# A change to a kernel

A Trainium2 kernel in raw Bass. Each change is traced through the code before it is run; then its result is given, and at the end why.

## The inputs

From the reference program:

~~~python
D_MODEL = 1024
BATCH = 1
SEQ = 256
DEPTH = 2
FOX_HEADS = 8
FOX_HEAD_DIM = 64
FOX_WIDTH = FOX_HEADS * FOX_HEAD_DIM
MLA_HEADS = 8
MLA_NOPE_DIM = 64
MLA_ROPE_DIM = 32
MLA_V_DIM = 64
MLA_WIDTH = MLA_HEADS * MLA_V_DIM
D_MIX = FOX_WIDTH + MLA_WIDTH
Q_LORA_RANK = 256
KV_LORA_RANK = 128
ROPE_THETA = 10000.0
IN_WIDTH = 3 * FOX_WIDTH + FOX_HEADS + Q_LORA_RANK + KV_LORA_RANK + MLA_ROPE_DIM
Q_BLOCK = 128
N_GROUPS = 8
EXPERTS_PER_GROUP = 4
N_EXPERTS = N_GROUPS * EXPERTS_PER_GROUP
TOP_K_IN_GROUP = 2
D_EXPERT = 256
EXPERT_BLOCK = 128
NORM_EPS = 1e-6
MIX_WIDTH = D_MODEL // 2
RET_HEAD_DIM = 128
RET_HEADS = MIX_WIDTH // RET_HEAD_DIM
RET_CHUNK = 128
ROPE_BASE = 10000.0
RWKV_HEAD_DIM = 64
RWKV_HEADS = MIX_WIDTH // RWKV_HEAD_DIM
DECAY_LORA = 64
AAA_LORA = 64
GATE_LORA = 128
CONV_WIDTH = 3
N_BRANCHES = 3
RET_COLS = 4 * MIX_WIDTH
RWKV_COLS = 3 * MIX_WIDTH + DECAY_LORA + AAA_LORA + GATE_LORA
CONV_COLS = 3 * MIX_WIDTH
N_GROUPS_2 = 4
TOP_K = 2
def setup_inputs(seed=0):
    out = dict(first_inputs(seed))
    for name, value in second_inputs(seed + 1).items():
        if name != "x":
            out[name + "_2"] = value
    return out
def setup_inputs(seed=0):
    import zlib
    import numpy as np
    out = dict(_drawn_inputs(seed))
    spreads = {}
    factors = {'q_norm': 2.889,
     'norm1_g_2': 3.206,
     'norm2_g_2': 3.994,
     'final_norm_g_2': 8.601,
     'b_ada_2': 2.672,
     'b_gate_2': 8.0,
     'ret_gn_g_2': 8.0,
     'rwkv_k_k_2': 17.804,
     'rwkv_gn_g_2': 29.979,
     'b_router_group_2': 22.755,
     'b_router_expert_2': 7.081}
    for name, (base, spread) in spreads.items():
        noise = np.random.default_rng([zlib.crc32(name.encode()), seed]).standard_normal(out[name].shape)
        drawn = base * np.exp(spread * noise) if base else spread * noise
        out[name] = __import__('jax').numpy.asarray(drawn.astype(out[name].dtype))
    for name, factor in factors.items():
        out[name] = (out[name] * factor).astype(out[name].dtype)
    return out
~~~

## The kernel

This version passes the check below. Parts that the changes do not touch are left out, as marked.

~~~python
from contextlib import ExitStack
import numpy as np
import concourse.bass as bass
from concourse import mybir
F32 = mybir.dt.float32
I32 = mybir.dt.int32
ALU = mybir.AluOpType
ACT = mybir.ActivationFunctionType
AX = mybir.AxisListType.X
P = 128
L = 2
T = 256
TT = T // P
D = 1024
KT = D // P
HEADS = 8
HD = 64
NOPE, ROPE = 64, 32
QKD = NOPE + ROPE
QR, KVR = 256, 128
REST = HEADS + QR + KVR + ROPE
# ... lines 22 to 24 left out
MW = 512
MT = MW // P
RH = 4
CH = 32
NCH = P // CH
EPS, HEPS, REPS = 1e-6, 1e-5, 64e-5
BIG = 1e30
RING = 6
SLOT = 4096
UQ_N, UKV_N = HEADS * QKD, HEADS * 2 * HD
CONST = {}
def constants():
# ... lines 37 to 56 left out
    scale = np.float32(P ** -0.5)
# ... lines 58 to 90 left out
ADA_CHUNKS, ADA_P1, ADA_HEADS = 12, 4, 2
MOE1 = 6
def build(nc, dram, out):
    ctx = ExitStack()
    with ctx:
# ... lines 96 to 98 left out
        def sem(name):
            s = owners[-1].enter_context(nc.semaphore(name))
            layer_sems.append(s)
            return s
        def step(eng, s):
            count = [0]
            def run(ins):
                count[0] += 1
                ins.then_inc(s, 1)
                eng.wait_ge(s, count[0])
            return run
        ring = sb("ring", [P, RING, SLOT])
        hT = sb("hT", [P, KT, T])
        xnT = sb("xnT", [P, KT, T])
# ... lines 113 to 115 left out
        row = sb("row", [1, 64])
        small = sb("small", [P, SMALL1])
        rope_tab = sb("rope_tab", [P, 2, TT, ROPE // 2])
# ... lines 119 to 125 left out
        spare = sb("spare", [P, 2])
        root_tok = sb("root_tok", [P, TT])[:, :]
        pc = sb("pc", [P, MT, TT * NCH])
        bank = [ctx.enter_context(nc.psum_tensor(f"bank{i}", [P, 512], F32)) for i in range(8)]
        def K(name, n=P):
            a, b = CONST[name]
            return cst[0:n, a:b]
        def V1(name):
            a, b = VEC1[name]
            return vec[:, a:b]
# ... lines 136 to 141 left out
        def ar(at, *shape, n=P):
            size = int(np.prod(shape))
            v = arena[0:n, at:at + size]
            if len(shape) == 2:
                v = v.rearrange("p (a b) -> p a b", a=shape[0])
            if len(shape) == 3:
                v = v.rearrange("p (a b c) -> p a b c", a=shape[0], b=shape[1])
            return v
        sets = [dict(loaded=[sem(f"w_loaded{i}_{s}") for s in range(RING)], used=sem(f"w_used{i}"), vec_in=sem(f"vec_in{i}")) for i in range(2)]
        turn = [0]
# ... lines 152 to 154 left out
        def w_loaded(s):
            return sets[turn[0]]["loaded"][s]
        def w_used():
            return sets[turn[0]]["used"]
        def load(sp, n, src, width=SLOT):
            if n >= RING:
                sp.wait_ge(w_used(), n - RING + 1)
            sp.dma_start(ring[:, place(n), 0:width], src).then_inc(w_loaded(n % RING), 16)
        def load_early(sp, n, at, src, width=SLOT):
            sp.dma_start(ring[:, at, 0:width], src).then_inc(sets[1 - turn[0]]["loaded"][n], 16)
        def arrived(pe, n):
            pe.wait_ge(w_loaded(n % RING), 16 * (n // RING + 1))
        def chunk(n, kt, width):
            return ring[:, place(n), 0:kt * width].rearrange("p (k w) -> p k w", k=kt)
        def vectors_early(sp, model, l, i):
            vec_in = sets[i]["vec_in"]
            if model == 1:
                parts = ((vec[:, 0:N1], "vec1"), (row[:, 0:HEADS], "row1"), (small[:], "small1"))
            else:
                parts = ((vec[:, 0:N2], "vec2"), (row[:, 0:R2_N], "row2"), (small[:, 0:SMALL2], "small2"))
            for dest, name in parts:
# ... lines 176 to 182 stand in the diff
            return [sem(f"ada_in{i}") for i in range(2)], sem("ada_used")
        def ada_load(sp, sems, l, ch, i, places):
            ada_in, ada_used = sems
            if i >= 2:
                sp.wait_ge(ada_used, i - 1)
            sp.dma_start(ar(places[i % 2], SLOT), dram["w_ada2"][l, ch]).then_inc(ada_in[i % 2], 16)
        def ada_dots(dve, sems, l, ch, i, places, c, js=range(4)):
            ada_in, ada_used = sems
            if js[0] == 0:
                dve.wait_ge(ada_in[i % 2], 16 * (i // 2 + 1))
            for j in js:
                w = ar(places[i % 2] + D * j, D)
                last = nc.vector.scalar_tensor_tensor(w, w, 1.0, c, ALU.mult, ALU.mult,
                                                      accum_out=mod_sums[:, l, 4 * ch + j:4 * ch + j + 1])
            if j == 3:
                last.then_inc(ada_used, 1)
        ang = ar(800, 2, TT, 80)
        ang2 = ar(1200, 2, TT, 80)
        half = (ROPE // 2, P // 2)
        c_loaded = sem("c_loaded")
        def sines(act, c_ready):
            for w, tab in enumerate((rope_tab, ret_tab)):
# ... lines 205 to 207 left out
            nc.scalar.activation(c_all, c_all, ACT.Silu).then_inc(c_ready, 1)
        def setup():
            in_loaded, x_loaded, cst_loaded = sem("in_loaded"), sem("x_loaded"), sem("cst_loaded")
            sums = norm_sems("n1a0")
            s_dve = sem("setup_dve")
# ... lines 213 to 217 left out
            with nc.Block() as block:
                @block.sync
                def _(sp):
                    sp.dma_start(hT[:], dram["x"]).then_inc(x_loaded, 16)
                    sp.dma_start(cst[:], dram["consts"]).then_inc(cst_loaded, 16)
                    sp.dma_start(pos_i[:, 0:TT], dram["positions"]).then_inc(in_loaded, 16)
                    sp.dma_start(pos_i[:, TT:2 * TT], dram["positions_2"]).then_inc(in_loaded, 16)
                    vectors_early(sp, 1, 0, 0)
                    sp.dma_start(c_all, dram["c_row"]).then_inc(c_loaded, 16)
                    sp.dma_start(vecg[:], dram["vecg"]).then_inc(c_loaded, 16)
                    for n, (src, width) in enumerate(first_chunks(1, 0)[0:4]):
                        load(sp, n, src, width)
# ... lines 230 to 259 left out
                def _(pe):
                    pe.wait_ge(cst_loaded, 16)
                    norm_sums(pe, sums, bank[0])
                @block.scalar
                def _(act):
                    act.wait_ge(x_loaded, 16)
                    norm_squares(act, sums, bank[0], known=True)
        sq, rstd = ar(11000, KT, T), ar(11000 + KT * T, T)
# ... lines 268 to 270 left out
        def norm_squares(act, sems, b, known=False, order=range(4)):
            added, sq_ready, sum_ready, root_ready = sems
# ... lines 273 to 278 left out
            nc.scalar.activation(rstd, b[:, 0:T], ACT.Ln, scale=1.0 / D, bias=EPS).then_inc(root_ready, 1)
            act.wait_ge(root_ready, 1)
            nc.scalar.activation(rstd, rstd, ACT.Exp, scale=-0.5).then_inc(root_ready, 1)
        def norm_sums(pe, sems, b, order=range(4)):
            added, sq_ready, sum_ready, root_ready = sems
            for i, q in enumerate(order):
                pe.wait_ge(sq_ready, i + 1)
                for k in (2 * q, 2 * q + 1):
                    last = nc.tensor.matmul(b[:, 0:T], K("ones"), sq[:, k, :], start=k == 2 * order[0], stop=i == 3 and k % 2 == 1)
            last.then_inc(sum_ready, 1)
        def norm_scale(dve, scaled, gain, dest):
            for k in range(KT):
                last = nc.vector.scalar_tensor_tensor(dest[:, k, :], hT[:, k, :], gain[:, k:k + 1], rstd, ALU.mult, ALU.mult)
                if scaled is not None:
                    last.then_inc(scaled, 1)
        def norm_shift(act, scaled, shifted, shift):
            for k in range(KT):
                act.wait_ge(scaled, k + 1)
                nc.scalar.activation(xnT[:, k, :], xnT[:, k, :], ACT.Identity, bias=shift[:, k:k + 1]).then_inc(shifted, 1)
        def route_squares(act, sems, sq, nr):
            added, sq_ready, sum_ready, root_ready, sq_added = sems
            nc.scalar.preload_act_table(ACT.Sqrt)
            for q in range(3):
                act.wait_ge(added, 2 * q + 2)
                nc.scalar.activation(sq[:, 2 * q:2 * q + 2, :], hT[:, 2 * q:2 * q + 2, :], ACT.Square).then_inc(sq_ready, 1)
            for d in range(6, KT):
                act.wait_ge(added, d + 1)
                nc.scalar.activation(sq[:, d, :], hT[:, d, :], ACT.Square).then_inc(sq_ready, 1)
            act.wait_ge(sum_ready, 1)
            nc.scalar.activation(root_tok, bank[4][:, 2 * nr:2 * nr + TT], ACT.Sqrt, scale=1.0 / D, bias=EPS).then_inc(root_ready, 1)
        def route_sums(pe, sems, w, nr, ds, first):
            added, sq_ready, sum_ready, root_ready, sq_added = sems
# ... lines 311 to 315 left out
        def route_squares_sum(pe, sems, sq, nr, d):
            added, sq_ready, sum_ready, root_ready, sq_added = sems
            if d == 0:
                pe.wait_ge(sq_added, 3)
            else:
                pe.wait_ge(sq_ready, d - 2)
            for t in range(TT):
                last = nc.tensor.matmul(bank[4][:, 2 * nr + t:2 * nr + t + 1], sq[:, d, P * t:P * t + P], K("ones")[:, 0:1], start=False, stop=d == KT - 1, skip_group_check=True)
            if d == KT - 1:
                last.then_inc(sum_ready, 1)
        def route_squares_add(dve, sems, sq, q):
# ... lines 327 to 330 left out
            nc.vector.tensor_tensor(sq[:, 0:2, :], sq[:, 0:2, :], sq[:, 2 * q:2 * q + 2, :], ALU.add).then_inc(sq_added, 1)
            if q == 2:
                dve.wait_ge(sq_added, 2)
                nc.vector.tensor_tensor(sq[:, 0, :], sq[:, 0, :], sq[:, 1, :], ALU.add).then_inc(sq_added, 1)
        def route_root(dve, sems):
            added, sq_ready, sum_ready, root_ready, sq_added = sems
            dve.wait_ge(root_ready, 1)
            nc.vector.reciprocal(root_tok, root_tok)
        fqT, fkT = ar(0, 4, T), ar(1024, 4, T)
        fv = ar(2048, TT, MW)
        rest = ar(3072, TT, REST)
        latn = ar(3920, TT, QR + KVR)
        cqT, ckvT = ar(4688, 2, T), ar(5200, T)
        qS = ar(5456, TT, HEADS * QKD).rearrange("p t (h d) -> p t h d", d=QKD)
        kS = ar(6992, TT, HEADS * QKD).rearrange("p t (h d) -> p t h d", d=QKD)
        vS = ar(8528, TT, MW)
        qmT, kmT = ar(9552, HEADS, T, n=QKD), ar(11600, HEADS, T, n=QKD)
        mixT = ar(13648, KT, T)
        lf = ar(15696, TT, HEADS)
        uq = small[:, 0:2 * UQ_N].rearrange("p (k n) -> p k n", k=2)
        ukv = small[:, 2 * UQ_N:2 * UQ_N + UKV_N]
# ... lines 352 to 364 stand in the diff
                            load(sp, n, *first_chunks(1, 0)[n])
                    for n in range(MOE1, MOE1 + 4):
# ... lines 367 to 520 stand in the diff
            COLS = P + T
            decay_in, decay_made, decay_ready, pick_ready, scores_ready, z_ready, top_ready, e_ready, r_ready, p_ready, p_turned, pT_ready, out_ready, out_taken = (
                sem(f"att_{n}") for n in ("decayin", "decaymade", "decay", "pick", "scores", "z", "top", "e", "r", "p", "turned", "pT", "out", "taken"))
            order = list(range(HEADS, NH)) + list(range(HEADS))
            zb = [ar(3072 + 384 * i, COLS) for i in range(6)]
            pT = [ar(5456 + 384 * i, COLS) for i in range(4)]
            pick = ar(7000, HEADS // 2, P)
            lfx = ar(7512, TT, P)
            decay = ar(7768, T)
            score_bank = [bank[i] for i in (0, 1, 6, 7)]
            top = [ar(15712 + 2 * i, 2) for i in range(2)]
            tot = [ar(15716 + 2 * i, 2) for i in range(2)]
            rec = [ar(15720 + 2 * i, 2) for i in range(2)]
            parts = ((0, P), (P, COLS))
            scale = (HD ** -0.5, QKD ** -0.5)
            def part(h):
                return slice(HD * (h % 2), HD * (h % 2) + HD)
            def v_of(h, t):
                return (fv if h < HEADS else vS)[:, t, HD * (h % HEADS):HD * (h % HEADS) + HD]
            with nc.Block() as block:
                @block.tensor
                def _(pe):
                    def scores(i):
# ... lines 544 to 546 left out
                        if order[2 * i] >= HEADS:
                            for n in pair:
                                h, o = order[n] - HEADS, score_bank[n % 4]
                                for t, (a, b) in enumerate(parts):
                                    last = nc.tensor.matmul(o[:, a:b], qmT[:, h, P * t:P * t + P], kmT[:, h, 0:b - a], start=True, stop=True)
# ... lines 552 to 571 left out
                    def turn(i):
                        for n in (2 * i, 2 * i + 1):
                            pe.wait_ge(p_ready, 2 * n + 2)
                            if n >= 2:
                                pe.wait_ge(pT_ready, n - 1)
                            for k in range(3):
                                last = nc.tensor.transpose(bank[2 + n % 2][:, P * k:P * k + P], zb[n % 6][:, P * k:P * k + P], K("ident"))
                            last.then_inc(p_turned, 1)
# ... lines 580 to 604 left out
                def _(pool):
                    nc.gpsimd.memset(lfx, 0.0).then_inc(decay_in, 1)
                    nc.gpsimd.tensor_tensor(pick, K("ones").unsqueeze(1).broadcast_to([P, HEADS // 2, P]), K("pair").unsqueeze(2).broadcast_to([P, HEADS // 2, P]),
                                            ALU.mult).then_inc(pick_ready, 1)
                    for n in range(NH):
                        pool.wait_ge(r_ready, n + 1)
                        for t, (a, b) in enumerate(parts):
                            z = zb[n % 6][:, a:b]
                            nc.gpsimd.tensor_tensor(z, z, rec[n % 2][:, t:t + 1].broadcast_to([P, b - a]), ALU.mult).then_inc(p_ready, 1)
# ... lines 614 to 649 left out
                def _(act):
                    def exps(n):
                        act.wait_ge(top_ready, n + 1)
                        for t, (a, b) in enumerate(parts):
                            nc.scalar.activation(zb[n % 6][:, a:b], zb[n % 6][:, a:b], ACT.Exp, bias=top[n % 2][:, t:t + 1],
                                                 accum_out=tot[n % 2][:, t:t + 1]).then_inc(e_ready, 1)
                    def to_sbuf(n):
                        act.wait_ge(p_turned, n + 1)
                        if n >= 4:
                            act.wait_ge(out_ready, n // 2 - 1)
                        nc.scalar.copy(pT[n % 4], bank[2 + n % 2][:, 0:COLS]).then_inc(pT_ready, 1)
# ... lines 661 to 669 left out
        def head_rms_out(l, ada, extra_in):
            sq_ready, sums_ready, log_ready, rstd_ready, mix_ready, proj_ready = (
                sem(f"mix_{n}") for n in ("sq", "sums", "log", "rstd", "ready", "proj"))
            norms = norm_sems("n1b") + (sem("n1b_sqadded"),)
            heads = ar(4096, KT, T)
            places = (0, 6144)
            out_bank = lambda j: bank[(5, 6, 7, 1, 2, 3, 0, 5)[j]]
            nr1 = NG1 + NE
            sq = ar(4096, KT, T)
# ... lines 679 to 681 left out
                def _(sp):
                    for i in range(ADA_HEADS):
                        ada_load(sp, ada, 0, L * ADA_P1 + ADA_HEADS * l + i, ADA_P1 + i, places)
                    sp.dma_start(extra[3], dram["w_exp1"][l, 6 + EXTRA1 - 1]).then_inc(extra_in, 16)
                    for n in range(MOE1 + 4, MOE1 + 6):
                        load(sp, n, moe1_chunk(l, n))
                @block.scalar
                def _(act):
                    nc.scalar.preload_act_table_set("natural_log_exp_and_others")
                    for b in range(4):
                        act.wait_ge(sums_ready, b + 1)
                        nc.scalar.activation(heads[:, 2 * b:2 * b + 2, :], bank[b][:, :].rearrange("p (a t) -> p a t", a=2), ACT.Ln, scale=1.0 / HD, bias=EPS).then_inc(log_ready, 1)
                        act.wait_ge(log_ready, b + 1)
                        nc.scalar.activation(heads[:, 2 * b:2 * b + 2, :], heads[:, 2 * b:2 * b + 2, :], ACT.Exp, scale=-0.5).then_inc(rstd_ready, 1)
                    route_squares(act, norms, sq, nr1)
# ... lines 697 to 779 left out
        def project2(l):
            half_made, taken, mixed_in, scaled, shifted, s_dve = (sem(f"p2_{n}") for n in ("half", "taken", "mixed", "scaled", "shifted", "dve"))
            rot_ready, turned, tr_ready, s_made, st_ready, o_made, o_taken = (sem(f"ret_{n}") for n in ("rot", "turned", "tr", "s", "st", "o", "taken"))
            mean_made, flat_ready, sq_ready, var_made, log_ready, rstd_ready = (sem(f"nret_{n}") for n in ("mean", "flat", "sq", "var", "log", "rstd"))
            low_shifted, low_ready, lora_made, w_ready, a_ready, g_ready, kk_ready, kk_sq, ss_made, ms_ready, kk_log, kn_ready = (
                sem(f"wkv_{n}") for n in ("lowsh", "low", "lora", "w", "a", "g", "kk", "kksq", "ss", "ms", "kklog", "kn"))
            ex_in, cum_ready, rk_ready, rk_made, bonus_ready, q_ready, ends_in, tok_turned = (
# ... lines 787 to 824 left out
                def _(sp):
                    for n in range(RING, MERGE + RING):
                        load2(sp, l, n)
# ... lines 828 to 855 left out
                                last = nc.tensor.transpose(bank[4 + i][:, P * h:P * h + P], x[:, P * h:P * h + P], K("ident"))
# ... lines 857 to 861 left out
                            last = nc.tensor.transpose(bank[4][:, P * h:P * h + P], qd[:, h, :], K("ident"))
# ... lines 863 to 885 left out
                            nc.tensor.matmul(bank[6 + i][:, :], K("ones"), y_ret[:, 2 * i:2 * i + 2, :], start=True, stop=True).then_inc(mean_made, 1)
# ... lines 887 to 889 left out
                            nc.tensor.matmul(bank[4 + i][:, :], K("ones"), nsq[:, 2 * i:2 * i + 2, :], start=True, stop=True).then_inc(var_made, 1)
# ... lines 891 to 913 left out
                                last = nc.tensor.transpose(bank[4 + b][:, P * j:P * j + P], x, K("ident"))
# ... lines 915 to 1006 left out
                def _(pool):
                    by_chunk = lambda x: x.rearrange("p j (c s) -> p j c s", s=CH)
                    ends = pc[:].unsqueeze(3).broadcast_to([P, MT, TT * NCH, CH])
                    pool.wait_ge(bonus_ready, 2)
                    pool.wait_ge(ends_in, 1)
                    nc.gpsimd.tensor_tensor(by_chunk(b_end), by_chunk(bT), ends, ALU.mult)
                    pool.wait_ge(ends_in, 2)
                    nc.gpsimd.tensor_tensor(by_chunk(k_end), by_chunk(kdT), ends, ALU.mult)
# ... lines 1015 to 1124 left out
                sem(f"chn_{n}") for n in ("turned", "tokact", "tokdve", "gsin", "gtmade", "gs", "next", "state", "rs", "yset", "ymade"))
# ... lines 1126 to 1188 left out
                                last = nc.tensor.transpose(bank[(3, 7)[t]][:, P * j:P * j + P], x[:, j, P * t:P * t + P], K("ident"))
# ... lines 1190 to 1222 left out
                                last = nc.tensor.transpose(bank[4 * t + w][:, P * j:P * j + P], fin[t][:, j, P * w:P * w + P], K("ident"))
# ... lines 1224 to 1331 left out
                def _(pool):
                    unit = K("unit")
                    pool.wait_ge(k_pairs, 2)
                    for c in range(NCH):
                        g = Gs[0][c].rearrange("p t (i m) -> p t i m", i=2)
                        ends_c = pc[:, :, c].rearrange("p (t i) -> p t i", t=2).unsqueeze(3).broadcast_to([P, 2, 2, HD])
                        nc.gpsimd.tensor_tensor(g, unit.unsqueeze(1).unsqueeze(1).broadcast_to([P, 2, 2, HD]), ends_c, ALU.mult).then_inc(gs_in, 1)
                    ends_1 = pc[:, :, NCH:NN].rearrange("p q c -> p c q").unsqueeze(3).broadcast_to([P, NCH, 4, HD])
                    nc.gpsimd.tensor_tensor(ar(1024, NCH, 4, HD), unit.unsqueeze(1).unsqueeze(1).broadcast_to([P, NCH, 4, HD]), ends_1, ALU.mult).then_inc(gs_in, 1)
# ... lines 1341 to 1539 left out
                def _(sp):
                    for e in (0, 1, 3):
                        sp.dma_start(extra[e], dram["w_exp2"][l, 12 - EXTRA2 + e]).then_inc(extra_in, 16)
                    for n in range(MOE2 + 4, MOE2 + RING):
                        load2(sp, l, n)
# ... lines 1545 to 1564 left out
                            nc.tensor.matmul(o, K("ones", 1), row[0:1, 0:R2_N], start=True, stop=False, skip_group_check=True)
                            pe.wait_ge(wr_ready, 1)
                            for k in range(KT):
                                last = nc.tensor.matmul(o, K("ones"), wr_shift[:, k, :], start=False, stop=k == KT - 1, skip_group_check=True)
# ... lines 1569 to 1575 left out
                def _(act):
                    route_squares(act, norms, sq, R2_N)
# ... lines 1578 to 1610 left out
        def moe(tag, feed, n0, f, extra_in, early, ng, gain, shift, gate_col, after):
# ... lines 1612 to 1629 left out
            def ar(o, *shape, n=P):
                size = int(np.prod(shape))
                v = (arena[0:n, o:o + size] if shared else small[0:n, o - at + SMALL2:o - at + SMALL2 + size])
                if len(shape) == 2:
                    v = v.rearrange("p (a b) -> p a b", a=shape[0])
                return v
# ... lines 1636 to 1658 left out
            with nc.Block() as block:
# ... lines 1660 to 1702 left out
                                last = nc.tensor.transpose(bank[(6, 7, 0, 1)[2 * t + i]][:, P * k:P * k + P], hT[:, 4 * i + k, P * t:P * t + P], K("ident"))
# ... lines 1704 to 1710 left out
                    nc.tensor.matmul(o[:, NE:2 * NE], K("ones"), sel[:, 0, :], start=True, stop=False)
                    nc.tensor.matmul(o[:, NE:2 * NE], tri[:, T + P:2 * T], sel[:, 1, :], start=False, stop=True)
                    for t in range(TT):
                        last = nc.tensor.matmul(o[:, 2 * NE:3 * NE], K("ones"), sel[:, t, :], start=t == 0, stop=t == TT - 1)
# ... lines 1715 to 1730 left out
                        nc.tensor.matmul(bank[b][:, 0:1], K("ones"), K("zeros"), start=True, stop=False, skip_group_check=True)
# ... lines 1732 to 1773 left out
                            last = nc.tensor.transpose(gate_bank[:, P * j:P * j + P], hid[:, P * j:P * j + P], K("ident"))
# ... lines 1775 to 1777 left out
                            last = nc.tensor.transpose(y0_bank[:, P * t:P * t + P], gw[:, t, :], K("ident"))
# ... lines 1779 to 1858 left out
                def _(dve):
# ... lines 1860 to 1917 left out
                    then(nc.vector.tensor_tensor_scan(cum, K("ones")[:, 0:NQ], rounds, 0.0, ALU.mult, ALU.add))
# ... lines 1919 to 1934 left out
                    def item(it, more):
# ... lines 1936 to 1955 left out
                        nc.vector.tensor_copy(Yw[:, 0:MW], y0_bank[:, :]).then_inc(y0_taken, 1)
# ... lines 1957 to 1969 left out
        def next_layer(last_used):
# ... lines 1971 to 1976 left out
                def _(sp):
                    for a, b in zip(firsts, lasts):
                        sp.sem_clear(range(a, b + 1))
            turn[0] = 1 - turn[0]
            base[0] = place(last_used)
        def final_norm1():
            norms = norm_sems("nf")
            with nc.Block() as block:
                @block.scalar
                def _(act):
                    norm_squares(act, norms, bank[0])
                @block.tensor
                def _(pe):
                    norm_sums(pe, norms, bank[0])
                @block.vector
                def _(dve):
                    norm_scale(dve, norms[0], VG("final_norm"), hT)
        def store():
            scaled, stored = sem("nf2_scaled"), sem("out_stored")
            with nc.Block() as block:
                @block.vector
                def _(dve):
                    norm_scale(dve, scaled, VG("final_norm_g_2"), hT)
                @block.sync
                def _(sp):
                    for i in range(4):
                        sp.wait_ge(scaled, 2 * i + 2)
                        sp.dma_start(out[:, 2 * i:2 * i + 2, :], hT[:, 2 * i:2 * i + 2, :]).then_inc(stored, 16)
                    sp.wait_ge(stored, 64)
        setup()
        for l in range(L):
            with ExitStack() as stack:
                owners.append(stack)
# ... lines 2010 to 2017 stand in the diff
                moe("e1", lambda q, n: dram["w_exp1"][l, 6 * q + n], MOE1, F1, extra_in, (2,), NG1, gains[:, 1, :], None, None, (1, 1) if l + 1 < L else (2, 0))
                next_layer(MOE1)
                owners.pop()
        final_norm1()
        for l in range(L):
            with ExitStack() as stack:
                owners.append(stack)
                layer_sems.clear()
                project2(l)
                rwkv_solve()
                merge(l)
                extra_in = sem("extra_in")
                project_out2(l, extra_in)
                moe("e2", lambda q, n: dram["w_exp2"][l, q * 12 + n], MOE2, F2, extra_in, (0, 1, 3), NG2, gains[:, 1, :], mod[:, 24:32], mod[:, 40:48], (2, l + 1) if l + 1 < L else None)
# ... lines 2032 to 2041 left out
def in_chunks(w, width=MW):
    k, n = w.shape[-2:]
    w = w.reshape(*w.shape[:-1], n // width, width)
# ... lines 2045 to 2052 left out
def layouts(i):
# ... lines 2054 to 2062 left out
    a["w_rest1"] = tiled(w_in[:, :, 3 * MW:])
# ... lines 2064 to 2069 left out
    ada = i["w_ada_2"].reshape(L, D, -1, 4, P)
# ... lines 2071 to 2082 left out
def kernel(**inputs):
# ... lines 2084 to 2087 left out
    dram = {n: nc.dram_tensor(f"in_{n}", a.shape, mybir.dt.from_np(a.dtype), kind="ExternalInput").ap() for n, a in arrays.items()}
# ... lines 2089 to 2093 left out
~~~

## The check

Each version is built for the chip and then run in the instruction-level simulator with its race detector on. The run must end, and the outputs must be finite and agree with the reference within bounds. A version can fail by a data race, a semaphore race, a deadlock, NaN or inf, wrong values, a read of memory that it has not written, or a refusal by the build. The simulator fills memory that was never written with NaN and refuses most reads of bytes that still belong to an earlier tile.

## Change 1, to the kernel above

~~~diff
--- before.py
+++ after.py
@@ -176,7 +176,7 @@
                 sp.dma_start(dest, dram[name][l]).then_inc(vec_in, 16)
         def first_chunks(model, l):
             if model == 1:
-                return [(dram["w_in1"][l, n], SLOT) for n in range(3)] + [(dram["w_rest1"][l], KT * REST)] + [(dram["w_o1"][l, n], SLOT) for n in range(2)]
+                return [(dram["w_rest1"][l], KT * REST)] + [(dram["w_in1"][l, n], SLOT) for n in range(3)] + [(dram["w_o1"][l, n], SLOT) for n in range(2)]
             return [(dram["w_in2"][l, n], SLOT) for n in range(RING)]
         c_all = ar(15744, D)
         def ada_sems():
@@ -352,13 +352,39 @@
         wr1 = small[:, 2 * UQ_N + UKV_N:SMALL1].rearrange("p (k n) -> p k n", k=KT)
         def moe1_chunk(l, n):
             return dram["w_exp1"][l, n - MOE1]
+        def rotate(then, x1, x2, cos, sin, tmp):
+            for o, a, b in ((tmp[0], x1, cos), (tmp[1], x2, sin), (tmp[2], x2, cos)):
+                nc.vector.tensor_tensor(o, a, b, ALU.mult)
+            then(nc.vector.tensor_tensor(tmp[3], x1, sin, ALU.mult))
+            nc.vector.tensor_tensor(x1, tmp[0], tmp[1], ALU.subtract)
+            then(nc.vector.tensor_tensor(x2, tmp[2], tmp[3], ALU.add))
         def project1(l, ada):
             scaled, c_ready = sem("n1a_scaled"), sem("c_ready")
-            places = (4096, 8192)
+            act_in, dve_in, sq_ready, log_ready, root_ready, lat_ready, turned, lat_T, forget_e, forget_l = (
+                sem(f"lat_{n}") for n in ("actin", "dvein", "sq", "log", "root", "lat", "turned", "T", "fe", "fl"))
+            q_ready, q_in, q_rotated, k_rotated, kv_ready, kv_in, qk_turned, act_taken, dve_taken, fv_ready = (
+                sem(f"qkv_{n}") for n in ("q", "qin", "qrot", "krot", "kv", "kvin", "turned", "acttaken", "dvetaken", "fv"))
+            s_dve = sem("lat_dve")
+            places = (17920, 9552)
+            junk = ar(13648, QR)
+            ss = ar(15712, 4)
+            e = ar(15720, TT, HEADS)
+            kr = rest[:, :, REST - ROPE:REST]
+            kr1, kr2 = kr[:, :, 0:ROPE // 2], kr[:, :, ROPE // 2:ROPE]
+            tmp = [ar(13904 + 256 * i, TT, HEADS * ROPE // 2).rearrange("p t (h d) -> p t h d", h=HEADS) for i in range(4)]
+            tmpk = [ar(14928 + 32 * i, TT, ROPE // 2) for i in range(4)]
+            fl = rest[:, :, 0:HEADS]
+            turn_bank = (2, 3, 4, 5, 6, 7, 2, 3)
+            def norm_part(i):
+                return i % 2, (HEADS, HEADS + QR)[i // 2], (QR, KVR)[i // 2]
+            def take_turned(copy, b):
+                return copy((qmT, kmT)[b // 4][:, 2 * (b % 4):2 * (b % 4) + 2, :], bank[turn_bank[b]][0:QKD, :].rearrange("p (h t) -> p h t", h=2))
             with nc.Block() as block:
                 @block.sync
                 def _(sp):
                     for i in range(ADA_P1):
+                        if i == 1:
+                            sp.wait_ge(scaled, KT)
                         ada_load(sp, ada, 0, ADA_P1 * l + i, i, places)
                     if l == 0:
                         for n in range(4, 6):
@@ -367,154 +393,157 @@
                         load(sp, n, moe1_chunk(l, n))
                 @block.tensor
                 def _(pe):
-                    for n in range(2):
-                        arrived(pe, n)
+                    def by_token(o, n, t, width, first=False):
+                        w = chunk(n, KT, width)
+                        for k in range(KT):
+                            if first and t == 0:
+                                pe.wait_ge(scaled, k + 1)
+                            last = nc.tensor.matmul(o[:, 0:width], xnT[:, k, P * t:P * t + P], w[:, k, :], start=k == 0, stop=k == KT - 1)
+                            if k == 0 and first:
+                                nc.tensor.matmul(o[:, 0:HEADS], K("ones", 1), row[0:1, 0:HEADS], start=False, stop=False)
+                        return last
+                    def by_feature(n, banks):
                         w = chunk(n, KT, MW)
                         for j in range(4):
                             for k in range(KT):
-                                if n == 0 and j == 0:
-                                    pe.wait_ge(scaled, k + 1)
-                                last = nc.tensor.matmul(bank[2 * n + j // 2][:, T * (j % 2):T * (j % 2) + T], w[:, k, P * j:P * j + P],
-                                                        xnT[:, k, :], start=k == 0, stop=k == KT - 1)
-                        last.then_inc(w_used(), 1)
-                    for n, width in ((2, MW), (3, REST)):
-                        arrived(pe, n)
-                        w = chunk(n, KT, width)
+                                last = nc.tensor.matmul(banks[j // 2][:, T * (j % 2):T * (j % 2) + T], w[:, k, P * j:P * j + P], xnT[:, k, :],
+                                                        start=k == 0, stop=k == KT - 1)
+                        return last
+                    def turn(b):
+                        src = (qS, kS)[b // 4]
+                        for i in range(2):
+                            for t in range(TT):
+                                last = nc.tensor.transpose(bank[turn_bank[b]][0:QKD, T * i + P * t:T * i + P * t + P], src[:, t, 2 * (b % 4) + i, :], K("ident"))
+                        last.then_inc(qk_turned, 1)
+                    arrived(pe, 0)
+                    for t in range(TT):
+                        last = by_token(bank[t], 0, t, REST, True)
+                    last.then_inc(w_used(), 1)
+                    arrived(pe, 1)
+                    by_feature(1, (bank[2], bank[3])).then_inc(w_used(), 1)
+                    pe.wait_ge(lat_ready, 4)
+                    for j in range(3):
                         for t in range(TT):
-                            o = bank[2 * n + t]
-                            for k in range(KT):
-                                last = nc.tensor.matmul(o[:, 0:width], xnT[:, k, P * t:P * t + P], w[:, k, :],
-                                                        start=k == 0, stop=k == KT - 1)
-                                if k == 0 and n == 3:
-                                    nc.tensor.matmul(o[:, 0:HEADS], K("ones", 1), row[0:1, 0:HEADS], start=False, stop=False)
-                        last.then_inc(w_used(), 1)
-                dests = [fqT[:, 0:2], fqT[:, 2:4], fkT[:, 0:2], fkT[:, 2:4], fv[:, 0], fv[:, 1], rest[:, 0], rest[:, 1]]
+                            last = nc.tensor.transpose(bank[4 + j // 2][:, T * (j % 2) + P * t:T * (j % 2) + P * t + P],
+                                                       latn[:, t, P * j:P * j + P], K("ident"))
+                    last.then_inc(turned, 1)
+                    arrived(pe, 2)
+                    by_feature(2, (bank[6], bank[7])).then_inc(w_used(), 1)
+                    pe.wait_ge(lat_T, 3)
+                    pe.wait_ge(act_in, 2)
+                    pe.wait_ge(dve_in, 2)
+                    for t in range(TT):
+                        for g in range(2):
+                            for k in range(2):
+                                last = nc.tensor.matmul(bank[2 * t + g][:, 0:4 * QKD], cqT[:, k, P * t:P * t + P],
+                                                        uq[:, k, 4 * QKD * g:4 * QKD * g + 4 * QKD], start=k == 0, stop=k == 1)
+                            last.then_inc(q_ready, 1)
+                    for t in range(TT):
+                        if t:
+                            pe.wait_ge(act_in, 3)
+                            pe.wait_ge(dve_in, 3)
+                        for g in range(2):
+                            nc.tensor.matmul(bank[4 + 2 * t + g][:, :], ckvT[:, P * t:P * t + P], ukv[:, 512 * g:512 * g + 512],
+                                             start=True, stop=True).then_inc(kv_ready, 1)
+                    arrived(pe, 3)
+                    pe.wait_ge(q_in, 2)
+                    by_token(bank[0], 3, 0, MW).then_inc(fv_ready, 1)
+                    pe.wait_ge(q_rotated, 1)
+                    pe.wait_ge(kv_in, 4)
+                    for b in range(4):
+                        turn(b)
+                    pe.wait_ge(k_rotated, 1)
+                    pe.wait_ge(kv_in, 8)
+                    for b in range(4, 8):
+                        if b == 6:
+                            pe.wait_ge(act_taken, 1)
+                        if b == 7:
+                            pe.wait_ge(dve_taken, 1)
+                        turn(b)
+                    by_token(bank[1], 3, 1, MW).then_inc(w_used(), 1)
                 @block.scalar
                 def _(act):
                     if l == 0:
                         sines(act, c_ready)
                         act.wait_ge(c_ready, 1)
+                    nc.scalar.preload_act_table_set("natural_log_exp_and_others")
+                    act.wait_ge(w_used(), 1)
+                    nc.scalar.copy(rest[:, 0], bank[0][:, 0:REST]).then_inc(act_in, 1)
+                    act.wait_ge(act_in, 1)
+                    act.wait_ge(dve_in, 1)
+                    for i in range(4):
+                        t, lo, n = norm_part(i)
+                        nc.scalar.activation(junk[:, 0:n], rest[:, t, lo:lo + n], ACT.Square, accum_out=ss[:, i:i + 1]).then_inc(sq_ready, 1)
+                        act.wait_ge(sq_ready, i + 1)
+                    for i, n in enumerate((QR, KVR)):
+                        nc.scalar.activation(ss[:, 2 * i:2 * i + 2], ss[:, 2 * i:2 * i + 2], ACT.Ln, scale=1.0 / n, bias=EPS).then_inc(log_ready, 1)
+                    act.wait_ge(log_ready, 2)
+                    nc.scalar.activation(ss, ss, ACT.Exp, scale=-0.5).then_inc(root_ready, 1)
+                    act.wait_ge(forget_e, 1)
+                    nc.scalar.activation(e, e, ACT.Exp, scale=-1.0).then_inc(forget_l, 1)
+                    act.wait_ge(forget_l, 1)
+                    nc.scalar.activation(e, e, ACT.Ln, bias=1.0).then_inc(forget_l, 1)
+                    for n, dest, b in ((1, fqT, 2), (2, fkT, 6)):
+                        act.wait_ge(w_used(), n + 1)
+                        nc.scalar.copy(dest[:, 0:2], bank[b][:, :]).then_inc(act_in, 1)
+                    for i in range(4):
+                        act.wait_ge(q_ready, i + 1)
+                        nc.scalar.copy(qS[:, i // 2, 4 * (i % 2):4 * (i % 2) + 4, :], bank[i][:, 0:4 * QKD]).then_inc(q_in, 1)
+                    for i in range(4):
+                        t, g = i // 2, i % 2
+                        act.wait_ge(kv_ready, i + 1)
+                        kv = bank[4 + i][:, :].rearrange("p (h d) -> p h d", h=4)
+                        nc.scalar.copy(kS[:, t, 4 * g:4 * g + 4, 0:NOPE], kv[:, :, 0:NOPE]).then_inc(kv_in, 1)
+                        nc.scalar.copy(vS[:, t, 256 * g:256 * g + 256].rearrange("p (h d) -> p h d", h=4), kv[:, :, NOPE:NOPE + HD]).then_inc(kv_in, 1)
+                    act.wait_ge(fv_ready, 1)
+                    nc.scalar.copy(fv[:, 0], bank[0][:, :])
                     for b in (0, 2, 4, 6):
-                        act.wait_ge(w_used(), b // 2 + 1)
-                        nc.scalar.copy(dests[b], bank[b][:, 0:REST if b == 6 else 512])
+                        act.wait_ge(qk_turned, b + 1)
+                        take_turned(nc.scalar.copy, b).then_inc(act_taken, 1)
+                    act.wait_ge(w_used(), 4)
+                    nc.scalar.copy(fv[:, 1], bank[1][:, :])
                 @block.vector
                 def _(dve):
+                    then = step(dve, s_dve)
+                    def dots(i):
+                        ada_dots(dve, ada, 0, ADA_P1 * l + i, i, places, c_all)
                     dve.wait_ge(sets[turn[0]]["vec_in"], 48)
                     norm_scale(dve, scaled, V1("attn_norm"), xnT)
                     if l == 0:
                         dve.wait_ge(c_ready, 1)
-                    for b in (1, 3, 5, 7):
-                        if b < 7:
-                            for i in ((0, 1), (2,), (3,))[b // 2]:
-                                ada_dots(dve, ada, 0, ADA_P1 * l + i, i, places, c_all)
-                        dve.wait_ge(w_used(), b // 2 + 1)
-                        nc.vector.tensor_copy(dests[b], bank[b][:, 0:REST if b == 7 else 512])
-        def rotate(then, x1, x2, cos, sin, tmp):
-            for o, a, b in ((tmp[0], x1, cos), (tmp[1], x2, sin), (tmp[2], x2, cos)):
-                nc.vector.tensor_tensor(o, a, b, ALU.mult)
-            then(nc.vector.tensor_tensor(tmp[3], x1, sin, ALU.mult))
-            nc.vector.tensor_tensor(x1, tmp[0], tmp[1], ALU.subtract)
-            then(nc.vector.tensor_tensor(x2, tmp[2], tmp[3], ALU.add))
-        def latents():
-            sq_ready, ms_ready, root_ready, lat_ready, turned, lat_T, q_ready, kv_ready, kv_ready2, q_in_sbuf, forget_e, forget_l = (
-                sem(f"lat_{n}") for n in ("sq", "ms", "root", "lat", "turned", "T", "q", "kv", "kv2", "qsb", "fe", "fl"))
-            s_dve = sem("lat_dve")
-            junk = ar(9552, QR)
-            ss = ar(15712, 4)
-            e = ar(15720, TT, HEADS)
-            kr = rest[:, :, REST - ROPE:REST]
-            kr1, kr2 = kr[:, :, 0:ROPE // 2], kr[:, :, ROPE // 2:ROPE]
-            tmp = [ar(9900 + 256 * i, TT, HEADS * ROPE // 2).rearrange("p t (h d) -> p t h d", h=HEADS) for i in range(4)]
-            tmpk = [ar(9900 + 32 * i, TT, ROPE // 2) for i in range(4)]
-            fl = rest[:, :, 0:HEADS]
-            with nc.Block() as block:
-                @block.scalar
-                def _(act):
+                    dve.wait_ge(w_used(), 1)
+                    nc.vector.tensor_copy(rest[:, 1], bank[1][:, 0:REST]).then_inc(dve_in, 1)
+                    dve.wait_ge(act_in, 1)
+                    dve.wait_ge(dve_in, 1)
+                    nc.vector.scalar_tensor_tensor(e, fl, -1.0, fl, ALU.mult, ALU.max).then_inc(forget_e, 1)
+                    rotate(then, kr1, kr2, rope_tab[:, 0], rope_tab[:, 1], tmpk)
+                    nc.vector.tensor_copy(kS[:, :, :, NOPE:QKD], kr.unsqueeze(2).broadcast_to([P, TT, HEADS, ROPE])).then_inc(k_rotated, 1)
+                    dve.wait_ge(root_ready, 1)
                     for i in range(4):
-                        t, lo, n = i % 2, (HEADS, HEADS + QR)[i // 2], (QR, KVR)[i // 2]
-                        nc.scalar.activation(junk[:, 0:n], rest[:, t, lo:lo + n], ACT.Square, accum_out=ss[:, i:i + 1]).then_inc(sq_ready, 1)
-                        act.wait_ge(sq_ready, i + 1)
-                    act.wait_ge(ms_ready, 1)
-                    nc.scalar.activation(ss, ss, ACT.Sqrt).then_inc(root_ready, 1)
-                    act.wait_ge(forget_e, 1)
-                    nc.scalar.activation(e, e, ACT.Exp, scale=-1.0).then_inc(forget_l, 1)
-                    act.wait_ge(forget_l, 1)
-                    nc.scalar.activation(e, e, ACT.Ln, bias=1.0).then_inc(forget_l, 1)
-                    for t in range(TT):
-                        act.wait_ge(q_ready, t + 1)
-                        for g in range(2):
-                            nc.scalar.copy(qS[:, t, 4 * g:4 * g + 4, :], bank[2 + 2 * t + g][:, 0:4 * QKD]).then_inc(q_in_sbuf, 1)
-                    for t in range(TT):
-                        act.wait_ge((kv_ready, kv_ready2)[t], 1)
-                        for g in range(2):
-                            kv = bank[(6, 0)[t] + g][:, :].rearrange("p (h d) -> p h d", h=4)
-                            nc.scalar.copy(kS[:, t, 4 * g:4 * g + 4, 0:NOPE], kv[:, :, 0:NOPE])
-                            nc.scalar.copy(vS[:, t, 256 * g:256 * g + 256].rearrange("p (h d) -> p h d", h=4), kv[:, :, NOPE:NOPE + HD])
-                @block.vector
-                def _(dve):
-                    then = step(dve, s_dve)
-                    dve.wait_ge(sq_ready, 4)
-                    nc.vector.tensor_scalar(ss[:, 0:2], ss[:, 0:2], 1.0 / QR, EPS, ALU.mult, ALU.add)
-                    nc.vector.tensor_scalar(ss[:, 2:4], ss[:, 2:4], 1.0 / KVR, EPS, ALU.mult, ALU.add).then_inc(ms_ready, 1)
-                    dve.wait_ge(root_ready, 1)
-                    then(nc.vector.reciprocal(ss, ss))
-                    for i in range(4):
-                        t, lo, n = i % 2, (HEADS, HEADS + QR)[i // 2], (QR, KVR)[i // 2]
+                        t, lo, n = norm_part(i)
                         nc.vector.tensor_scalar(latn[:, t, lo - HEADS:lo - HEADS + n], rest[:, t, lo:lo + n], ss[:, i:i + 1], None,
                                                 ALU.mult).then_inc(lat_ready, 1)
-                    nc.vector.scalar_tensor_tensor(e, fl, -1.0, fl, ALU.mult, ALU.max).then_inc(forget_e, 1)
-                    rotate(then, kr1, kr2, rope_tab[:, 0], rope_tab[:, 1], tmpk)
-                    nc.vector.tensor_copy(kS[:, :, :, NOPE:QKD], kr.unsqueeze(2).broadcast_to([P, TT, HEADS, ROPE]))
+                    dve.wait_ge(forget_l, 2)
+                    nc.vector.scalar_tensor_tensor(lf, fl, 0.0, e, ALU.min, ALU.subtract)
+                    dots(0)
+                    dve.wait_ge(w_used(), 2)
+                    nc.vector.tensor_copy(fqT[:, 2:4], bank[3][:, :]).then_inc(dve_in, 1)
                     dve.wait_ge(turned, 1)
                     for j in range(2):
-                        nc.vector.tensor_scalar(cqT[:, j, :], bank[0][:, T * j:T * j + T], V1("q_norm")[:, j:j + 1], None, ALU.mult).then_inc(lat_T, 1)
-                    nc.vector.tensor_scalar(ckvT, bank[1][:, 0:T], V1("kv_norm"), None, ALU.mult).then_inc(lat_T, 1)
-                    dve.wait_ge(forget_l, 2)
-                    nc.vector.scalar_tensor_tensor(lf, fl, 0.0, e, ALU.min, ALU.subtract)
-                    dve.wait_ge(q_in_sbuf, 4)
+                        nc.vector.tensor_scalar(cqT[:, j, :], bank[4][:, T * j:T * j + T], V1("q_norm")[:, j:j + 1], None, ALU.mult).then_inc(lat_T, 1)
+                    nc.vector.tensor_scalar(ckvT, bank[5][:, 0:T], V1("kv_norm"), None, ALU.mult).then_inc(lat_T, 1)
+                    dots(1)
+                    dots(2)
+                    dve.wait_ge(w_used(), 3)
+                    nc.vector.tensor_copy(fkT[:, 2:4], bank[7][:, :]).then_inc(dve_in, 1)
+                    dots(3)
+                    dve.wait_ge(q_in, 4)
                     cos, sin = (rope_tab[:, i].unsqueeze(2).broadcast_to([P, TT, HEADS, ROPE // 2]) for i in range(2))
                     rotate(then, qS[:, :, :, NOPE:NOPE + ROPE // 2], qS[:, :, :, NOPE + ROPE // 2:QKD], cos, sin, tmp)
-                @block.tensor
-                def _(pe):
-                    pe.wait_ge(lat_ready, 4)
-                    for j in range(3):
-                        for t in range(TT):
-                            last = nc.tensor.transpose(bank[j // 2][:, T * (j % 2) + P * t:T * (j % 2) + P * t + P],
-                                                       latn[:, t, P * j:P * j + P], K("ident"))
-                    last.then_inc(turned, 1)
-                    pe.wait_ge(lat_T, 3)
-                    for t in range(TT):
-                        for g in range(2):
-                            for k in range(2):
-                                last = nc.tensor.matmul(bank[2 + 2 * t + g][:, 0:4 * QKD], cqT[:, k, P * t:P * t + P],
-                                                        uq[:, k, 4 * QKD * g:4 * QKD * g + 4 * QKD], start=k == 0, stop=k == 1)
-                        last.then_inc(q_ready, 1)
-                    for t in range(TT):
-                        for g in range(2):
-                            last = nc.tensor.matmul(bank[(6, 0)[t] + g][:, :], ckvT[:, P * t:P * t + P], ukv[:, 512 * g:512 * g + 512],
-                                                    start=True, stop=True)
-                        last.then_inc((kv_ready, kv_ready2)[t], 1)
-        def turn_qk():
-            turned = sem("qk_turned")
-            with nc.Block() as block:
-                @block.tensor
-                def _(pe):
-                    for b in range(8):
-                        src = (qS, kS)[b // 4]
-                        for i in range(2):
-                            for t in range(TT):
-                                last = nc.tensor.transpose(bank[b][0:QKD, T * i + P * t:T * i + P * t + P], src[:, t, 2 * (b % 4) + i, :], K("ident"))
-                        last.then_inc(turned, 1)
-                def to_sbuf(eng, copy, banks):
-                    for b in banks:
-                        eng.wait_ge(turned, b + 1)
-                        copy((qmT, kmT)[b // 4][:, 2 * (b % 4):2 * (b % 4) + 2, :], bank[b][0:QKD, :].rearrange("p (h t) -> p h t", h=2))
-                @block.scalar
-                def _(act):
-                    to_sbuf(act, nc.scalar.copy, (0, 2, 4, 6))
-                @block.vector
-                def _(dve):
-                    to_sbuf(dve, nc.vector.tensor_copy, (1, 3, 5, 7))
+                    nc.vector.memset(spare[:, 1:2], 0.0).then_inc(q_rotated, 1)
+                    for b in (1, 3, 5, 7):
+                        dve.wait_ge(qk_turned, b + 1)
+                        take_turned(nc.vector.tensor_copy, b).then_inc(dve_taken, 1)
         def attention():
             NH = 2 * HEADS
             NPAIR = NH // 2
@@ -2010,8 +2039,6 @@
                 layer_sems.clear()
                 ada = ada_sems()
                 project1(l, ada)
-                latents()
-                turn_qk()
                 attention()
                 extra_in = sem("extra_in")
                 head_rms_out(l, ada, extra_in)
~~~

### Trace

1. The diff, in order.
- `first_chunks(1, l)` puts `w_rest1` first, then three `w_in1` chunks; `w_o1` stays at 4 and 5.
- `rotate` moves up unchanged.
- `project1` gains 20 `lat_`/`qkv_` semaphores and `lat_dve`. The ada places become 17920 and 9552; `junk`, `tmp` and `tmpk` move to 13648..15056.
- SP waits `scaled` 8 before ada load 1.
- The PE, ACT and DVE bodies now also hold the latents and the q/k turning, over banks 0 to 7. `spare[:, 1:2]` gets a memset.
- `latents()` and `turn_qk()` go, with their block boundaries.

2. Chunk numbers. Chunk 0 is rest: `by_token(bank[t], 0, t, REST, True)` reads width 8*424 = 3392, which is what was loaded. Chunk 1 feeds `fqT`, 2 feeds `fkT`, 3 feeds `fv`. `w_used` rises to 1, 2, 3, 4 as before. SP loads 6, 7, 8, 9 wait for 1, 2, 3, 4, and chunk 3 is released only after the second `by_token(bank[1], 3, 1, MW)`. No slot is overwritten early.

3. Ada places. Load 0 writes 17920..22016. `c_all` ends at 16768 and `kmT` at 13648, so no printed local buffer is there. The arena size and the `extra` slots are in omitted lines, so the bound cannot be formed. Load 1 writes 9552..13648, over `sq` (11000..13048) and `rstd` (13048..13304). Does `norm_scale` still read `rstd`? `sp.wait_ge(scaled, KT)` follows all eight reads. The squares were consumed before `rstd` existed.

4. The far end of place 9552: `qmT` and `kmT` fill exactly 9552..13648. Could ACT write `qmT` while `dots(3)` uses its weights? DVE order is `dots(3)`, wait `q_in` 4, rotate, memset with `q_rotated`. PE waits `q_rotated` 1 before `turn(0)`, and ACT waits `qk_turned` 1. The Trainium skill's PSUM page states the VectorE queue is strict FIFO, and its rotate waits lie between. Every ada load has landed, because `dots(3)` waited `ada_in[1]` 32. Ordered.

5. Other arena spans: `latn` 3920..4688, `cqT` ..5200, `ckvT` ..5456, `qS` ..6992, `kS` ..8528, `vS` ..9552: all clear of both places. `junk` 13648..13904, `tmp` 13904..14928, `tmpk` 14928..15056 lie in `mixT`, which this block does not write. `lf` 15696..15712, `ss` ..15716, `e` 15720..15736, `c_all` from 15744: disjoint. `ang` at 800 and `ang2` at 1200 overlap `fqT`/`fkT`; ACT writes those after its `sines`, and DVE writes `fqT[:, 2:4]` after `c_ready` 1.

6. `rope_tab` is now read in the block that makes it at l=0. `sines` ends in the Silu that raises `c_ready`; DVE waits `c_ready` 1 and later `act_in` 1, raised by still later ACT work. In layer 1 the table is already there. `row`, `vec` and `small` arrive through DVE's `vec_in` 48, then `scaled`, on which PE waits before the first matmul, so `uq` and `ukv` are covered.

7. Latents. ACT writes `rest[:, 0]`, DVE `rest[:, 1]`, and each waits `act_in` 1 and `dve_in` 1. The squares read columns 8..392, while rotate writes 392..424. Squares i=0..3 each wait `sq_ready` i+1, so `ss` is whole before Ln. Both Ln operations precede `log_ready` 2, then Exp at -0.5 gives the reciprocal root of mean plus EPS: the same value as the old Sqrt and reciprocal. `e` passes DVE to ACT by `forget_e`, back by `forget_l` 2. Each `latn` piece waits `root_ready`; PE waits `lat_ready` 4.

8. Banks, first half. Rest uses 0 and 1; fq 2 and 3; latent transposes 4 and 5; fk 6 and 7. Q matmuls write 0, 1, 2, 3: PE waits `act_in` 2 (banks 0, 2 read) and `dve_in` 2 (banks 1, 3 read), plus `lat_T` 3. KV t=0 writes 4, 5, whose reads end with `lat_T` 3. KV t=1 writes 6, 7 after `act_in` 3 and `dve_in` 3, which are the fk copies. Each q and kv bank has its own increment, so ACT reads bank i only when PE has moved past it.

9. Banks, second half. `fv` t=0 goes to bank 0 after `q_in` 2. `turn` 0..3 goes to 2, 3, 4, 5: 2 and 3 were read by `q_in` 4 (through `q_rotated`), 4 and 5 by `kv_in` 4. `turn` 4, 5 go to 6, 7 after `kv_in` 8. `turn` 6 reuses 2 after `act_taken` 1, which is b=0; `turn` 7 reuses 3 after `dve_taken` 1, which is b=1. `fv` t=1 goes to bank 1, read by `q_in` 2. The ending ACT copy waits `w_used` 4. No same-bank overlap appears. The accumulation groups in a shared fq or fk bank run one after another, so no `start` cuts an open sum.

10. Does the head bias survive? At t=0 and t=1 the k=0 matmul starts bank t, then the ones-by-`row` matmul adds to columns 0..8, then k=1..7 add. It adds once per token tile.

11. Data for the turns. The `kS` rope columns come with `k_rotated`, nope columns and both t with `kv_in` 8; `qS` whole by `q_in` 4 and the rotate. The writes of `kS` by ACT (0:64) and DVE (64:96) are disjoint.

12. Possible cycles. SP: ada 2 needs `ada_used` 1 (`dots(0)`), ada 3 needs 2 (`dots(1)`). `dots(0)` needs load 0, `w_used` 1 and ACT's forget work, none of which needs SP's later loads. PE for q waits `dve_in` 2, before `dots(1)`; KV t=1 waits `dve_in` 3, after `dots(2)`, whose load needs `ada_used` 1. `dots(3)` needs load 3, after `ada_used` 2. Loads 4 to 9 are not needed here. ACT waits `w_used` 3 before the q copies; PE reaches it on `lat_ready` 4 and chunk 2 alone. Nothing circles.

13. Semaphores: each new one has a single incrementing engine and rises monotonically. The count grows by about seven; the total cannot be formed from printed lines. `spare[:, 1:2]` has no other printed user in this block.

14. Weighing: no step found a fault. The riskiest new access is the turned `qmT`/`kmT` write over the ada weights at 9552, closed by `pe.wait_ge(q_rotated, 1)` behind `dots(3)`. What remains is the unseen arena bound for 17920..22016. The forecast is a pass.

Verdict before the run: it passes the check (chance of passing: 84 in 100).

### Result

The version passed the check. It also gave the right result on a Trainium2 chip.

## Why change 1 passed

A near version failed with a data race:

~~~text
PsumBankConflict: PSUM bank conflict (core 0): Activation READ(bank1) and the earlier DVE READ(bank1) both use PSUM bank 1, partitions 0-31, and nothing orders them: the earlier instruction is DVE instruction #75 and engine Activation is only synchronized with DVE instructions through #71.
Prior Instruction I-491 : DVE TensorCopy wait:S[w_used0]>=4 out=[dt.float32@arena_set+2816:[[22016, 128], [1, 256]]] in=[dt.float32@bank1_set+256:[[512, 128], [1, 256]]] 
Current Instruction I-410 : ACT TensorCopy wait:S[w_used0]>=4 out=[dt.float32@arena_set+2560:[[22016, 128], [1, 256]]] in=[dt.float32@bank1_set:[[512, 128], [1, 256]]] 
~~~

From that version to this one:

~~~diff
--- before.py
+++ after.py
@@ -502,5 +502,5 @@
                         take_turned(nc.scalar.copy, b).then_inc(act_taken, 1)
                     act.wait_ge(w_used(), 4)
-                    nc.scalar.copy(fv[:, 1, 0:MW // 2], bank[1][:, 0:MW // 2])
+                    nc.scalar.copy(fv[:, 1], bank[1][:, :])
                 @block.vector
                 def _(dve):
@@ -545,6 +545,4 @@
                         dve.wait_ge(qk_turned, b + 1)
                         take_turned(nc.vector.tensor_copy, b).then_inc(dve_taken, 1)
-                    dve.wait_ge(w_used(), 4)
-                    nc.vector.tensor_copy(fv[:, 1, MW // 2:MW], bank[1][:, MW // 2:MW])
         def attention():
             NH = 2 * HEADS
~~~

The easiest place to break is bank 1, filled last by `by_token(bank[1], 3, 1, MW).then_inc(w_used(), 1)`. In this version only ScalarE empties it, after `act.wait_ge(w_used(), 4)`, with `nc.scalar.copy(fv[:, 1], bank[1][:, :])`.

The near version split that copy: ScalarE read columns 0..256 and VectorE 256..512, each behind `w_used` 4. That wait orders both after the matmuls but not against each other. The message names this pair, I-410 on ACT and I-491 on DVE, both reading bank1. Their columns and destinations (`arena_set+2560` and `+2816`) are disjoint, yet it reports a conflict.

The deciding rule is in the message and in the Trainium skill's PSUM page: two engines must not access one bank and quadrant at once, reads against reads and disjoint columns included. That page measured such reads raising the error and mostly returning wrong data. The near version on a chip: not run.

The other evacuations also give each filling of a bank to one engine: rest, fq and fk alternate between ScalarE and VectorE, the latent transposes go to VectorE, q, kv and `fv` t=0 go to ScalarE, and `take_turned` takes even `b` on ScalarE and odd on VectorE. Refills wait for the earlier reader: bank 1's last filling follows `pe.wait_ge(q_in, 2)`, banks 2 and 3 follow `act_taken` and `dve_taken`.

The trace in hindsight. The forecast was right. Steps 8 and 9 decided it by following each bank from its fill to its reader and to its next fill; step 9 gives bank 1 to "the ending ACT copy". Reader against reader was not tested as a separate question, and step 14 named `qmT`/`kmT` as the riskiest access instead.

Recounted: 3392 loaded columns, 21 new semaphores against 14 removed, a growth of seven.

Steps 3 and 14 left the arena bound open. The message prints a row of 22016 elements, so 17920 + 4096 ends exactly at its edge. The pass settles that the semaphore total in step 13 fitted. Users of `spare` and `extra` in left-out lines stayed unseen.

To carry over. When blocks are merged and PSUM evacuation is shared between ScalarE and VectorE, check for each filling of a bank that its readers on different engines are ordered with each other, not merely after the matmul, even if they read disjoint columns.
